# A change to a kernel

A Trainium2 kernel in raw Bass for eight cores. Each change is traced through the code before it is run; then its result is given, and at the end why.

## The reference

~~~python
import jax, jax.numpy as jnp
from jax import lax
import numpy as np
D_MODEL = 2048
BATCH = 8
SEQ = 2048
DEPTH = 4
HEAD_DIM = 128
DIL_GROUPS = ((128, 1), (512, 4), (2048, 16))
HEADS_PER_GROUP = 4
N_ATTN_HEADS = HEADS_PER_GROUP * len(DIL_GROUPS)
ATTN_WIDTH = N_ATTN_HEADS * HEAD_DIM
ATTN_OUT_WIDTH = HEADS_PER_GROUP * HEAD_DIM
BAND_BLOCK = 64
NEG_INF = -1e30
CONV_WIDTH = D_MODEL // 2
CONV_KERNEL = 31
N_MEM = 256
X_HEADS = 4
X_HEAD_DIM = D_MODEL // X_HEADS
D_FF = -(-8 * D_MODEL // (3 * 256)) * 256
IN_WIDTH = 2 * CONV_WIDTH + 3 * ATTN_WIDTH + 2 * D_MODEL
EPS = 1e-6
kernel_name = "hybrid_conformer_dilated_encoder"
def rms_norm(x, g):
    xf = x.astype(jnp.float32)
    y = xf * lax.rsqrt(jnp.mean(xf * xf, axis=-1, keepdims=True) + EPS)
    return (y * g.astype(jnp.float32)).astype(x.dtype)
def layer_norm(x, g, b):
    xf = x.astype(jnp.float32)
    mu = jnp.mean(xf, axis=-1, keepdims=True)
    var = jnp.mean(jnp.square(xf - mu), axis=-1, keepdims=True)
    y = (xf - mu) * lax.rsqrt(var + EPS)
    return (y * g.astype(jnp.float32) + b.astype(jnp.float32)).astype(x.dtype)
def alibi_slopes(n):
    return jnp.exp2(-8.0 * (jnp.arange(n, dtype=jnp.float32) + 1.0) / n)
def conformer_conv_branch(u, w_dw, b_dw, ln_g, ln_b):
    a, gate = jnp.split(u, 2, axis=-1)
    h = a * jax.nn.sigmoid(gate)
    pad = CONV_KERNEL // 2
    h = lax.conv_general_dilated(
        h, w_dw[:, None, :].astype(h.dtype), window_strides=(1,), padding=[(pad, pad)],
        dimension_numbers=("NWC", "WIO", "NWC"), feature_group_count=h.shape[-1]) + b_dw
    h = layer_norm(h, ln_g, ln_b)
    return jax.nn.silu(h)
def dilated_window_attention(q, k, v, window, dilation, slopes):
    B, S, H, Dh = q.shape
    half = window // (2 * dilation)
    L = S // dilation
    nb = -(-L // BAND_BLOCK)
    Lp = nb * BAND_BLOCK
    def to_sub(t):
        return t.reshape(B, L, dilation, H, Dh).transpose(0, 2, 3, 1, 4).astype(jnp.float32)
    qs = jnp.pad(to_sub(q), ((0, 0), (0, 0), (0, 0), (0, Lp - L), (0, 0)))
    kv_pad = ((0, 0), (0, 0), (0, 0), (BAND_BLOCK, Lp - L + BAND_BLOCK), (0, 0))
    kp = jnp.pad(to_sub(k), kv_pad)
    vp = jnp.pad(to_sub(v), kv_pad)
    qb = qs.reshape(B, dilation, H, nb, BAND_BLOCK, Dh)
    def band(t):
        return jnp.concatenate(
            [t[:, :, :, o:o + Lp].reshape(B, dilation, H, nb, BAND_BLOCK, Dh)
             for o in (0, BAND_BLOCK, 2 * BAND_BLOCK)], axis=4)
    kb = band(kp)
    vb = band(vp)
    jq = jnp.arange(Lp).reshape(nb, BAND_BLOCK)
    jk = (jnp.arange(nb)[:, None] * BAND_BLOCK
          + jnp.arange(3 * BAND_BLOCK)[None, :] - BAND_BLOCK)
    rel = jk[:, None, :] - jq[:, :, None]
    valid = (jnp.abs(rel) <= half) & (jk[:, None, :] >= 0) & (jk[:, None, :] < L)
    dist = (dilation * jnp.abs(rel)).astype(jnp.float32)
    s = jnp.einsum("brhnqd,brhnkd->brhnqk", qb, kb) * (Dh ** -0.5)
    s = s - slopes[:, None, None, None] * dist
    s = jnp.where(valid, s, NEG_INF)
    m = jnp.max(s, axis=-1, keepdims=True)
    p = jnp.exp(s - m)
    den = jnp.sum(p, axis=-1, keepdims=True)
    o = jnp.einsum("brhnqk,brhnkd->brhnqd", p, vb) / den
    lse = (m + jnp.log(den))[..., 0]
    o = o.reshape(B, dilation, H, Lp, Dh)[:, :, :, :L].transpose(0, 3, 1, 2, 4).reshape(B, S, H, Dh)
    lse = lse.reshape(B, dilation, H, Lp)[:, :, :, :L].transpose(0, 3, 1, 2).reshape(B, S, H)
    return o, lse
def dilated_mixture_branch(q, k, v):
    B, S, _ = q.shape
    q = q.reshape(B, S, N_ATTN_HEADS, HEAD_DIM)
    k = k.reshape(B, S, N_ATTN_HEADS, HEAD_DIM)
    v = v.reshape(B, S, N_ATTN_HEADS, HEAD_DIM)
    slopes = alibi_slopes(N_ATTN_HEADS)
    outs, lses = [], []
    for g, (window, dilation) in enumerate(DIL_GROUPS):
        hs = slice(g * HEADS_PER_GROUP, (g + 1) * HEADS_PER_GROUP)
        o, lse = dilated_window_attention(q[:, :, hs], k[:, :, hs], v[:, :, hs],
                                          window, dilation, slopes[hs])
        outs.append(o)
        lses.append(lse)
    alpha = jax.nn.softmax(jnp.stack(lses, axis=0), axis=0)
    y = jnp.sum(alpha[..., None] * jnp.stack(outs, axis=0), axis=0)
    return y.reshape(B, S, ATTN_OUT_WIDTH).astype(v.dtype)
def memory_cross_attention(h, memn, w_cq, w_ck, w_cv, w_co):
    B, S, _ = h.shape
    M = memn.shape[1]
    q = (h @ w_cq).reshape(B, S, X_HEADS, X_HEAD_DIM)
    k = (memn @ w_ck).reshape(B, M, X_HEADS, X_HEAD_DIM)
    v = (memn @ w_cv).reshape(B, M, X_HEADS, X_HEAD_DIM)
    s = jnp.einsum("bshd,bmhd->bhsm", q.astype(jnp.float32), k.astype(jnp.float32)) * (X_HEAD_DIM ** -0.5)
    p = jax.nn.softmax(s, axis=-1)
    o = jnp.einsum("bhsm,bmhd->bshd", p, v.astype(jnp.float32)).astype(h.dtype)
    return o.reshape(B, S, D_MODEL) @ w_co
def swiglu_ffn(h, w_gate, w_up, w_down):
    return (jax.nn.silu(h @ w_gate) * (h @ w_up)) @ w_down
def setup_inputs(seed: int = 0) -> dict:
    key = jax.random.key(seed)
    ks = jax.random.split(key, 24)
    f32 = jnp.float32
    def w(k, shape, fan_in):
        return jax.random.normal(k, shape, f32) * (fan_in ** -0.5)
    def gain(k, shape):
        return 1.0 + 0.02 * jax.random.normal(k, shape, f32)
    def bias(k, shape):
        return 0.02 * jax.random.normal(k, shape, f32)
    L = DEPTH
    return {
        "x": jax.random.normal(ks[0], (BATCH, SEQ, D_MODEL), f32),
        "mem": jax.random.normal(ks[1], (BATCH, N_MEM, D_MODEL), f32),
        "w_in": w(ks[2], (L, D_MODEL, IN_WIDTH), D_MODEL),
        "w_dw": w(ks[3], (L, CONV_KERNEL, CONV_WIDTH), CONV_KERNEL),
        "b_dw": bias(ks[4], (L, CONV_WIDTH)),
        "conv_ln_g": gain(ks[5], (L, CONV_WIDTH)),
        "conv_ln_b": bias(ks[6], (L, CONV_WIDTH)),
        "w_conv_out": w(ks[7], (L, CONV_WIDTH, D_MODEL), CONV_WIDTH),
        "w_attn_proj": w(ks[8], (L, ATTN_OUT_WIDTH, D_MODEL), ATTN_OUT_WIDTH),
        "w_o": w(ks[9], (L, D_MODEL, D_MODEL), D_MODEL),
        "g_mix_pre": gain(ks[10], (L, D_MODEL)),
        "g_mix_post": gain(ks[11], (L, D_MODEL)),
        "g_mem": gain(ks[12], (L, D_MODEL)),
        "w_cq": w(ks[13], (L, D_MODEL, D_MODEL), D_MODEL),
        "w_ck": w(ks[14], (L, D_MODEL, D_MODEL), D_MODEL),
        "w_cv": w(ks[15], (L, D_MODEL, D_MODEL), D_MODEL),
        "w_co": w(ks[16], (L, D_MODEL, D_MODEL), D_MODEL),
        "g_x_pre": gain(ks[17], (L, D_MODEL)),
        "g_x_post": gain(ks[18], (L, D_MODEL)),
        "w_ffn_gate": w(ks[19], (L, D_MODEL, D_FF), D_MODEL),
        "w_ffn_up": w(ks[20], (L, D_MODEL, D_FF), D_MODEL),
        "w_ffn_down": w(ks[21], (L, D_FF, D_MODEL), D_FF),
        "g_ffn_pre": gain(ks[22], (L, D_MODEL)),
        "g_ffn_post": gain(ks[23], (L, D_MODEL)),
    }
def reference(x, mem, w_in, w_dw, b_dw, conv_ln_g, conv_ln_b, w_conv_out, w_attn_proj, w_o,
              g_mix_pre, g_mix_post, g_mem, w_cq, w_ck, w_cv, w_co, g_x_pre, g_x_post,
              w_ffn_gate, w_ffn_up, w_ffn_down, g_ffn_pre, g_ffn_post):
    c0 = 2 * CONV_WIDTH
    c1 = c0 + ATTN_WIDTH
    c2 = c1 + ATTN_WIDTH
    c3 = c2 + ATTN_WIDTH
    c4 = c3 + D_MODEL
    for l in range(DEPTH):
        h = rms_norm(x, g_mix_pre[l])
        z = h @ w_in[l]
        u_conv, q, k, v, ga, gb = jnp.split(z, [c0, c1, c2, c3, c4], axis=-1)
        y_conv = conformer_conv_branch(u_conv, w_dw[l], b_dw[l], conv_ln_g[l], conv_ln_b[l]) @ w_conv_out[l]
        y_attn = dilated_mixture_branch(q, k, v) @ w_attn_proj[l]
        merged = jax.nn.sigmoid(ga) * y_conv + jax.nn.sigmoid(gb) * y_attn
        x = x + rms_norm(merged @ w_o[l], g_mix_post[l])
        h = rms_norm(x, g_x_pre[l])
        memn = rms_norm(mem, g_mem[l])
        x = x + rms_norm(memory_cross_attention(h, memn, w_cq[l], w_ck[l], w_cv[l], w_co[l]), g_x_post[l])
        h = rms_norm(x, g_ffn_pre[l])
        x = x + rms_norm(swiglu_ffn(h, w_ffn_gate[l], w_ffn_up[l], w_ffn_down[l]), g_ffn_post[l])
    return x
~~~

## The kernel

This version passes the check below. Parts that the changes do not touch are left out, as marked.

~~~python
import contextlib
import numpy as np
import concourse.bass as bass
import concourse.mybir as mybir
from concourse.bass_utils import run_bass_kernel_spmd
F32 = mybir.dt.float32
BF16 = mybir.dt.bfloat16
AF = mybir.ActivationFunctionType
ALU = mybir.AluOpType
D = 2048
SEQ = 2048
NMEM = 256
# ... lines 13 to 20 left out
class Op:
    __slots__ = ("eng", "fn", "deps", "signal", "val", "is_dma", "sem", "epoch", "extra_wait", "end")
    def __init__(self, eng, fn, is_dma, epoch):
        self.eng = eng
        self.fn = fn
        self.deps = []
        self.signal = is_dma
        self.val = None
        self.is_dma = is_dma
        self.sem = None
        self.epoch = epoch
        self.extra_wait = None
class Sched:
    def __init__(self):
        self.ops = {e: [] for e in ENGS}
        self.last_w = {}
        self.readers = {}
        self.epoch = 0
        self.free = {e: 0.0 for e in ENGS}
        self.dma_free = 0.0
# ... lines 41 to 54 left out
    def time(self, o, dma, us):
# ... lines 56 to 59 left out
        if dma:
# ... lines 61 to 68 left out
    def op(self, eng, fn, reads=(), writes=(), dma=False, us=1.1):
        o = Op(eng, fn, dma, self.epoch)
        deps = {}
        for r in reads:
            w = self.last_w.get(r)
            if w is not None:
                deps[id(w)] = w
        for r in writes:
            w = self.last_w.get(r)
            if w is not None:
                deps[id(w)] = w
            for rd in self.readers.get(r, ()):
                deps[id(rd)] = rd
        for d in deps.values():
            if d is o:
                continue
            if d.eng == "pe" and eng == "pe" and not d.is_dma and not dma:
                continue
            d.signal = True
            o.deps.append(d)
        self.time(o, dma, us)
        for r in writes:
            self.last_w[r] = o
            self.readers[r] = []
        for r in reads:
            self.readers.setdefault(r, []).append(o)
        self.ops[eng].append(o)
        return o
# ... lines 97 to 119 left out
                    o.sem = esem[(e, o.epoch)]
        block = stack.enter_context(nc.Block())
        def replay(e):
            def body(eng):
                seen = {}
                for o in self.ops[e]:
                    waits = []
                    if o.extra_wait is not None:
                        waits.append(o.extra_wait)
                    for d in o.deps:
                        waits.append((d.sem, d.val))
                    for (s, v) in waits:
                        key = id(s)
                        if seen.get(key, 0) >= v:
                            continue
                        seen[key] = v
                        eng.wait_ge(s, v)
                    inst = o.fn(eng)
                    if o.signal:
                        inst.then_inc(o.sem, 16 if o.is_dma else 1)
            return body
        block.tensor(replay("pe"))
        block.scalar(replay("act"))
        block.vector(replay("dve"))
        block.gpsimd(replay("pool"))
        block.sync(replay("sp"))
KB = 1024
NTU = 128
NT = SEQ // NTU
NSLOT = 5
LOOK = 40.0
HA_OFF = 0
RING_OFF = 64 * KB
R0 = RING_OFF + NSLOT * 4 * KB
R_KB = 121
ARENA_BYTES = R0 + R_KB * KB
MM = 0.216
def mask_index(hd, o):
    g = hd // 4
    if g < 2:
# ... lines 160 to 168 stand in the diff
        self.slot = None
class Item:
    __slots__ = ("run", "us", "pieces", "fence")
    def __init__(self, run, us, pieces, fence):
        self.run = run
        self.us = us
        self.pieces = pieces
        self.fence = fence
def O(eng, fn, reads=(), writes=(), dma=False, us=1.1):
    return (eng, fn, reads, writes, dma, us)
class Chain:
    def __init__(self, stages, tag, gates=None):
        self.stages = stages
        self.pos = 0
        self.gates = dict(gates or {})
        self.tag = tag
    def done(self):
        return self.pos >= len(self.stages)
class Background:
    def __init__(self, S):
        self.S = S
        self.chains = []
        self.look = {"act": 3.0, "dve": 3.0, "pool": 3.0, "sp": 2.0, "pe": 0.0}
        self.back = {"act": 4.0, "dve": 5.0, "pool": 6.0, "sp": 4.0, "pe": 0.0}
    def add(self, chain):
        self.chains.append(chain)
        return chain
    def gate(self, c):
        g = c.gates.get(c.pos)
        if g is None:
            return None
        if not g.done():
            return g
        del c.gates[c.pos]
        return None
    def ready(self, c):
        o = c.stages[c.pos][0]
        return self.S.ready(o[2], o[3])
    def issue(self, c):
        for o in c.stages[c.pos]:
# ... lines 209 to 223 left out
    def need(self, tags):
        while True:
            left = [c for c in self.chains if c.tag in tags and not c.done()]
            if not left:
                break
            best = None
            for c in left:
                g = self.gate(c)
                while g is not None:
                    c = g
                    g = self.gate(c)
                r = self.ready(c)
                if best is None or r < best[0]:
                    best = (r, c)
            self.issue(best[1])
        self.chains = [c for c in self.chains if not c.done()]
def build_program(depth=DEPTH):
    nc = bass.Bass("TRN2", target_bir_lowering=False)
    L = depth
    def dram(name, shape, kind, dt=F32):
        return nc.dram_tensor(name, list(shape), dt, kind=kind).ap()
    xT_in = dram("xT", [NT, 128, 16 * NTU], "ExternalInput")
    memT_in = dram("memT", [D, NMEM], "ExternalInput")
    w_in_t = dram("w_in", [L * 84, 128, 16, 128], "ExternalInput")
    w_co_t = dram("w_conv_out", [L * 16, 128, 8, 128], "ExternalInput")
    w_ap_t = dram("w_attn_proj", [L * 16, 128, 4, 128], "ExternalInput")
    w_o_t = dram("w_o", [L * 16, 128, 16, 128], "ExternalInput")
    w_cq_t = dram("w_cq", [L * 16, 128, 16, 128], "ExternalInput")
    w_ck_t = dram("w_ck", [L * 16, 128, 16, 128], "ExternalInput")
    w_cv_t = dram("w_cv", [L * 16, 128, 16, 128], "ExternalInput")
    w_cx_t = dram("w_co", [L * 16, 128, 4, 512], "ExternalInput")
    w_fg_t = dram("w_ffn_gate", [L * 44, 128, 16, 128], "ExternalInput")
    w_fu_t = dram("w_ffn_up", [L * 44, 128, 16, 128], "ExternalInput")
    w_fd_t = dram("w_ffn_down", [L * 16, 128, 44, 128], "ExternalInput")
    NTAP = 8 * NSH * PH
    w_dw_t = dram("w_dw", [L * 8, 128, NTAP + 8], "ExternalInput")
    vecs_in = dram("vecs", [128, L * NV], "ExternalInput")
    mask_in = dram("masks", [128, 29 * 128 + 16], "ExternalInput")
    outT = dram("outT", [NT, 128, 16 * NTU], "ExternalOutput")
    xs = dram("xs_scratch", [NT, 128, 16 * NTU], "Internal")
# ... lines 264 to 269 stand in the diff
    st = contextlib.ExitStack()
    with st:
        arena = st.enter_context(nc.sbuf_tensor("arena", [128, ARENA_BYTES // 2], BF16))
        VEC = st.enter_context(nc.sbuf_tensor("vec", [128, L * NV], F32))
        ONES = st.enter_context(nc.sbuf_tensor("ones", [128, 128], BF16))
        M16 = st.enter_context(nc.sbuf_tensor("m16", [128, 16], BF16))
        IDN = st.enter_context(nc.sbuf_tensor("idn", [128, 128], BF16))
        XST = st.enter_context(nc.sbuf_tensor("xst", [128, 16], F32))
        EPST = st.enter_context(nc.sbuf_tensor("epst", [128, 1], F32))
        PS = st.enter_context(nc.psum_tensor("ps", [128, 4096], F32))
        def banks(b, n, off=0):
            return PS[:, b * 512 + off: b * 512 + off + n]
        def pk(*bs):
            return [("ps", b) for b in bs]
        def keys(off, nbytes):
            return [("A", k) for k in range(off // 512, (off + nbytes - 1) // 512 + 1)]
        def av(off, nbytes, dt=BF16):
            assert off + nbytes <= ARENA_BYTES, (off, nbytes)
            v = arena[:, off // 2: (off + nbytes) // 2]
            if dt == F32:
                v = v.bitcast(F32)
            return v, keys(off, nbytes)
        def rv(off_kb, kb, dt=BF16):
            assert off_kb + kb <= R_KB, (off_kb, kb)
            return av(R0 + int(off_kb * KB), int(kb * KB), dt)
        def rk(off_kb, kb):
            return keys(R0 + int(off_kb * KB), int(kb * KB))
        HA = arena[:, 0: 32768].rearrange("p (c n) -> p c n", c=16)
        def ha_keys(t0=0, t1=SEQ):
            return [("HA", k) for k in range(t0 // NTU, (t1 - 1) // NTU + 1)]
        S.op("sp", lambda e: e.dma_start(out=VEC[:], in_=vecs_in), writes=["vec"], dma=True)
        S.op("dve", lambda e: e.memset(ONES[:], 1.0), writes=["ones"])
        S.op("dve", lambda e: e.memset(EPST[:], EPS), writes=["eps"])
        S.op("pool", lambda e: e.dma_start(out=M16[:], in_=mask_in[:, 28 * 128:28 * 128 + 16]), writes=["m16"], dma=True)
        S.op("pool", lambda e: e.dma_start(out=IDN[:], in_=mask_in[:, 28 * 128 + 16:29 * 128 + 16]), writes=["idn"], dma=True)
        def vec(l, idx, c):
            o = l * NV + idx * 16 + c
            return VEC[:, o:o + 1]
        def cvec(l, idx, cc):
            o = l * NV + 112 + idx * 8 + cc
            return VEC[:, o:o + 1]
        G_MIX_PRE, G_MIX_POST, G_MEM, G_X_PRE, G_X_POST, G_FFN_PRE, G_FFN_POST = range(7)
        BG = Background(S)
        items = []
        def add(run, us=0.0, pieces=(), fence=False):
# ... lines 315 to 321 left out
        def root(ra, src, reads, keys, scale, us):
            return [O("act", lambda e: e.activation(out=ra, in_=src, func=AF.Ln, scale=scale, bias=EPST[:]),
                      reads + ["eps"], keys, us=us + 0.6),
                    O("act", lambda e: e.activation(out=ra, in_=ra, func=AF.Exp, scale=-0.5), keys, keys, us=us)]
        def y_stat(tag, ry):
# ... lines 327 to 333 left out
            return BG.add(Chain([[O("pe", mm, abk + ["ones"], pbs, us=0.5)] + root(ra, banks(6, 1024), pbs, rkk, 1.0 / D, 1.1)], tag))
        def tile_chain(tag, t, buf, yr, l, g_pre, x_src, x_dst, prev, stat, final=False, gain="pool", slot=0, pre=False):
# ... lines 336 to 363 left out
            if not final:
                rxa, rxk = RX[slot]
                ssp = banks(7, NTU, slot % 4 * NTU)
# ... lines 367 to 389 left out
            return BG.add(Chain(stages, tag, gates))
        def ubuf(a_kb, b_kb=None):
            return rv(a_kb, 8, F32), rv(a_kb + 8 if b_kb is None else b_kb, 8, F32)
        def tags(name, t0, t1):
            return {(name, t) for t in range(t0, t1)}
        def evac_y(l, g_post, yi, m, t0, n, b0, ysb, sqb):
# ... lines 396 to 398 left out
            src = banks(b0, n)
# ... lines 400 to 402 left out
            S.op("act", lambda e: e.activation(out=YS[:, 0:n], in_=src, func=AF.Copy, scale=vec(l, g_post, m)),
# ... lines 404 to 406 left out
            if m == 0:
                S.op("act", lambda e: e.activation(out=acc, in_=src, func=AF.Square), reads=pk(*nb), writes=acck)
            else:
                S.op("act", lambda e: e.activation(out=SQ[:, 0:n], in_=src, func=AF.Square), reads=pk(*nb), writes=sqk)
            S.op("act", lambda e: e.dma_start(out=ys[yi][tl:tl + nt, :, m * NTU:(m + 1) * NTU].rearrange("t p n -> p t n"),
                                              in_=YS[:, 0:n].rearrange("p (t n) -> p t n", t=nt)),
                 reads=ysk, writes=[("ys", yi, m, t) for t in range(tl, tl + nt)], dma=True, us=1.8)
            if 0 < m < 15:
                S.op("pool", lambda e: e.tensor_tensor(out=acc, in0=acc, in1=SQ[:, 0:n], op=ALU.add), reads=acck + sqk, writes=acck, us=2.4)
            elif m == 15:
                BG.need({"s1", "s2", "s3"})
# ... lines 418 to 423 left out
        def half_mm(p, rhs_fn, rkeys, kcn, b0, k0=0, ktot=None):
            ktot = kcn if ktot is None else ktot
            wv = p.view
            for q0 in range(0, kcn, 8):
                q1 = min(q0 + 8, kcn)
# ... lines 429 to 434 left out
                S.op("pe", mm, reads=p.keys + rkeys, writes=pk(b0, b0 + 1), us=2 * (q1 - q0) * MM)
                if q1 < kcn:
                    BG.step()
# ... lines 438 to 445 left out
        AO3 = [rv(32 + 8 * i, 8)[0].rearrange("p (c n) -> p c n", c=4) for i in range(2)]
        AOF = rv(32, 16)[0].rearrange("p (h c n) -> p h c n", h=2, c=4)
        MEMN, mn_k = rv(113, 8)
        MEMN3 = MEMN.rearrange("p (c n) -> p c n", c=16)
        KXV, kxv_k = rv(105, 8)
        KXV3 = KXV.rearrange("p (c n) -> p c n", c=16)
        KVST = [rv(101, 2), rv(103, 2)]
        MASK, mask_k = rv(94, 7)
        def mem_norm(l, after):
            MEMF, mf_k = rv(82, 8, F32)
            MSQ, ms_k = rv(90, 4)
            RM, rm_k = rv(94, 0.5, F32)
            M3 = MEMF.rearrange("p (c n) -> p c n", c=16)
            Q3 = MSQ.rearrange("p (c n) -> p c n", c=16)
            prev = after
            for q in range(2):
                qs = slice(q * 128, (q + 1) * 128)
                def ss(e):
                    for c in range(16):
                        i = e.matmul(banks(6, 128), lhsT=ONES[:], rhs=Q3[:, c, :], start=(c == 0), stop=(c == 15))
                    return i
                def mk(h, qs=qs):
                    def f(e):
                        for c in range(8 * h, 8 * h + 8):
                            i = e.scalar_tensor_tensor(out=MEMN3[:, c, qs], in0=M3[:, c, :], scalar=vec(l, G_MEM, c), in1=RM,
                                                       op0=ALU.mult, op1=ALU.mult)
                        return i
                    return [O("dve", f, mf_k + rm_k + ["vec"], mn_k, us=2.9)]
                prev = BG.add(Chain([
                    [O("sp", lambda e, qs=qs: e.dma_start(out=M3, in_=memT_in.rearrange("(c p) n -> p c n", p=128)[:, :, qs]),
                       (), mf_k, True, 4.0)],
                    [O("act", lambda e: e.activation(out=MSQ, in_=MEMF, func=AF.Square), mf_k, ms_k, us=2.0)],
                    [O("pe", ss, ms_k + ["ones"], pk(6), us=0.95)] + root(RM, banks(6, 128), pk(6), rm_k, 1.0 / D, 0.4), mk(0), mk(1)],
                    ("mem", l), {0: prev} if prev is not None else {}))
        def glu_stage(l):
            SIG = [rv(48 + 2 * i, 2) for i in range(2)]
            UST = [rv(52 + 2 * i, 2) for i in range(2)]
            CU = [rv(56 + 4.5 * i, 4.5) for i in range(2)]
            DG = [rv(65 + 5 * i, 5) for i in range(2)]
            CO = [rv(75 + 2 * i, 2) for i in range(2)]
# ... lines 486 to 493 stand in the diff
                us, usk = UST[par]
                def run_g():
                    b0 = next_pair()
                    half_mm(gp, ha_rhs(hf), half_ha(hf), 16, b0)
                    S.op("act", lambda e: e.activation(out=sg, in_=banks(b0, 1024), func=AF.Sigmoid), reads=pk(b0, b0 + 1), writes=sgk)
                def run_a():
                    b1 = next_pair()
                    half_mm(ap_, ha_rhs(hf), half_ha(hf), 16, b1)
                    S.op("dve", lambda e: e.tensor_tensor(
                        out=us.rearrange("p (q a) -> p q a", q=PH), in0=banks(b1, 1024).rearrange("p (a q) -> p q a", q=PH),
                        in1=sg.rearrange("p (a q) -> p q a", q=PH), op=ALU.mult), reads=pk(b1, b1 + 1) + sgk, writes=usk)
                    S.op("sp", lambda e: e.dma_start(out=ud[cc][:, :, hf * 128:(hf + 1) * 128], in_=us.rearrange("p (q a) -> p q a", q=PH)),
                         reads=usk, writes=[("ud", cc, hf)], dma=True)
                add(run_g, 32 * MM, (gp,))
                add(run_a, 32 * MM, (ap_,))
            co_ctr = [0]
            def cu3(cc):
                return CU[cc % 2][0][:, 0:8 * 260].rearrange("p (g a) -> p g a", g=8)
            def conv_load(cc):
                u3, uk = cu3(cc), CU[cc % 2][1]
                w, wk = WT[cc % 2]
                S.op("sp", lambda e: e.dma_start(out=w[:, 0:NTAP + 8], in_=w_dw_t[l * 8 + cc]), writes=wk, dma=True, us=0.7)
                S.op("dve", lambda e: e.memset(u3[:, :, 0:2], 0.0), writes=uk, us=0.1)
                S.op("dve", lambda e: e.memset(u3[:, :, 258:260], 0.0), writes=uk, us=0.1)
                for p in range(PH):
                    S.op("sp", lambda e, p=p: e.dma_start(out=u3[16 * p:16 * (p + 1), :, 2:258],
                                                          in_=ud[cc].rearrange("(g c) q a -> q c g a", c=16)[p]),
                         reads=[("ud", cc, 0), ("ud", cc, 1)] + uk, writes=[("CU", cc % 2, p)], dma=True, us=0.25)
            def conv_taps(cc):
                w, wk = WT[cc % 2]
                nv = 4 * NSH * PH
                for h4 in range(2):
                    dg, dgk = DG[h4]
                    S.op("dve", lambda e, dg=dg, h4=h4: e.tensor_tensor(
                        out=dg.rearrange("p (v c) -> p v c", c=16), in0=M16[:].unsqueeze(1).broadcast_to([128, nv, 16]),
                        in1=w[:, h4 * nv:(h4 + 1) * nv].unsqueeze(2).broadcast_to([128, nv, 16]), op=ALU.mult),
                        reads=["m16"] + wk, writes=dgk, us=2.9)
            def conv_run(cc, h4):
                u3 = cu3(cc)
                ukk = CU[cc % 2][1] + [("CU", cc % 2, p) for p in range(PH)]
# ... lines 534 to 536 left out
                def cmm(e):
                    d4 = dg.rearrange("p (g s m) -> p g s m", g=4, s=NSH)
                    for g in range(4):
                        for s in range(NSH):
                            i = e.matmul(banks(b0, 256, g * 256), lhsT=d4[:, g, s, :],
                                         rhs=u3[:, h4 * 4 + g, s:s + 256], start=(s == 0), stop=(s == NSH - 1))
# ... lines 543 to 550 left out
                for q in range(PH):
                    S.op("sp", lambda e, q=q: e.dma_start(
                        out=cd[cc].rearrange("(g c) q b -> q c g b", c=16)[q][:, 4 * h4:4 * h4 + 4, :],
                        in_=co[16 * q:16 * (q + 1), :].rearrange("p (g b) -> p g b", g=4)),
                        reads=cok, writes=[("cd", cc, h4, q)], dma=True, us=0.15)
# ... lines 556 to 562 left out
            def conv_back(cc):
                for hh in range(2):
                    S.op("sp", lambda e, hh=hh: e.dma_start(
                        out=SC3[hh][:, cc, :], in_=cd[cc][:, 4 * hh:4 * hh + 4, :].rearrange("p q b -> p (q b)")),
                        reads=[("cd", cc, h4, q) for h4 in range(2) for q in range(PH)], writes=sc_keys(hh, cc, cc + 1), dma=True)
            for cc in range(8):
                glu(cc, 0)
            add(lambda: (BG.need(tags("u3", 8, 16) | tags("u0", 8, 16)), mem_norm(l, None)))
# ... lines 571 to 579 left out
        def ln_chains(l):
# ... lines 581 to 612 left out
            prev = BG.add(Chain(stages, ("ln", l)))
            MEAN4 = MEAN.rearrange("p (h q b) -> p h q b", h=2, q=4)
            RSTD4 = RSTD.rearrange("p (h q b) -> p h q b", h=2, q=4)
            for cc in range(8):
# ... lines 617 to 630 left out
                prev = BG.add(Chain([st_[0][0], st_[0][1], st_[1][0], st_[1][1], st_[2][0], st_[2][1]], ("ln", l), {0: prev}))
        def kv_items(l):
            out = []
            pw = {}
            def k_item(m, wt):
                p = Piece(wt[l * 16 + m])
                def f():
                    def mm(e):
                        for kc in range(16):
                            i = e.matmul(banks(7, 256), lhsT=p.view[:, kc, :], rhs=MEMN3[:, kc, :], start=(kc == 0), stop=(kc == 15))
                        return i
                    S.op("pe", mm, reads=p.keys + mn_k, writes=pk(7), us=1.8)
                    S.op("act", lambda e: e.activation(out=KXV3[:, m, :], in_=banks(7, 256), func=AF.Copy), reads=pk(7), writes=kxv_k, us=0.4)
                out.append((f, 8.5 * MM, (p,)))
            def wk_item(c, hp):
                if hp == 0:
                    pw["w"] = Piece(w_cq_t[l * 16 + c], 2)
                p = pw["w"]
                sb, sbk = KVST[c % 2]
                def f():
                    def mm(e):
                        for h in range(2):
                            for dc in range(4):
                                i = e.matmul(banks(7, 256, h * 256), lhsT=p.view[:, 4 * (2 * hp + h) + dc, :],
                                             rhs=KXV3[:, 4 * (2 * hp + h) + dc, :], start=(dc == 0), stop=(dc == 3))
                        return i
                    S.op("pe", mm, reads=p.keys + kxv_k, writes=pk(7), us=0.9)
                    S.op("act", lambda e: e.activation(out=sb[:, hp * 512:(hp + 1) * 512], in_=banks(7, 512), func=AF.Copy,
                                                       scale=vec(l, G_X_PRE, c)), reads=pk(7) + ["vec"], writes=sbk, us=0.7)
                    if hp == 1:
                        S.op("act", lambda e: e.dma_start(out=wk_d[c], in_=sb), reads=sbk, writes=[("wk", c)], dma=True, us=0.8)
                out.append((f, 4.3 * MM, (p,)))
            def vw_item(h, n4, mt):
                if mt == 0:
                    pw["w"] = Piece(w_cx_t[l * 16 + h * 4 + n4], 2)
                p = pw["w"]
                sb, sbk = KVST[n4 % 2]
                def f():
                    def mm(e):
                        for dc in range(4):
                            i = e.matmul(banks(7, 512), lhsT=KXV3[:, 4 * h + dc, mt * 128:(mt + 1) * 128], rhs=p.view[:, dc, :],
                                         start=(dc == 0), stop=(dc == 3))
                        return i
                    S.op("pe", mm, reads=p.keys + kxv_k, writes=pk(7), us=0.9)
                    S.op("act", lambda e: e.activation(out=sb[:, mt * 512:(mt + 1) * 512], in_=banks(7, 512), func=AF.Copy),
                         reads=pk(7), writes=sbk, us=0.65)
                    if mt == 1:
                        S.op("act", lambda e: e.dma_start(out=vw_d[2 * h:2 * h + 2, :, n4 * 512:(n4 + 1) * 512].rearrange("t p n -> p t n"),
                                                          in_=sb.rearrange("p (t n) -> p t n", t=2)),
                             reads=sbk, writes=[("vw", h, n4)], dma=True, us=0.9)
# ... lines 681 to 693 left out
        def attention(l, conv_tail):
# ... lines 695 to 705 left out
            def proj_items(n):
# ... lines 707 to 712 left out
                for (chunk, (dstT, dk)) in ((16 + hd, QT[par]), (28 + hd, KT[par])):
                    p = Piece(w_in_t[l * 84 + chunk], 2)
# ... lines 715 to 730 left out
                pv_ = Piece(w_in_t[l * 84 + 40 + hd], 4)
                for tq in range(4):
                    def itv(tq=tq):
                        def vmm(e):
                            for tl in range(4):
# ... lines 736 to 738 left out
                                for kc in range(16):
                                    i = e.matmul(banks(7, 128, tl * 128),
                                                 lhsT=HA[:, kc, start: start + 127 * d + 1: d],
                                                 rhs=pv_.view[:, kc, :], start=(kc == 0), stop=(kc == 15))
                            return i
                        S.op("pe", vmm, reads=pv_.keys + hk_all, writes=pk(7), us=3.8)
# ... lines 745 to 756 left out
            def attn_items(n):
# ... lines 758 to 767 left out
                for c in range(4):
# ... lines 769 to 798 left out
                    def pv_item(c=c, st_=st_):
# ... lines 800 to 804 left out
                        def pvmm(e):
# ... lines 806 to 813 left out
                            os_ = list(rng_o.keys())
# ... lines 815 to 824 left out
                        if g == 0:
                            BG.need({("ad", c)})
# ... lines 827 to 844 left out
                        if g == 2 and c == 3:
                            for q in range(4):
                                sl = slice(512 * q, 512 * (q + 1))
                                ak, dk_ = acco_k[4 * q:4 * q + 4], accd_k[4 * q:4 * q + 4]
                                BG.add(Chain([
# ... lines 850 to 855 left out
            add(lambda: BG.need({("mem", l)}))
            add(lambda: S.op("pool", lambda e: e.dma_start(out=MASK, in_=mask_in[:, 0:28 * 128]), writes=mask_k, dma=True))
# ... lines 858 to 881 left out
            for n in range(12):
                A = attn_items(n)
                P = proj_items(n + 1) if n + 1 < 12 else []
                for c in range(4):
# ... lines 886 to 895 left out
                    if n == 2 and c == 3:
                        add(lambda: BG.need({("ln", l)}))
# ... lines 898 to 903 left out
            add(lambda: BG.need({("ad", q) for q in range(4)}))
# ... lines 905 to 908 left out
        def gates(l, hf):
            (SGA, sgak), (SGB, sgbk) = SGX
            def proj(src, rhs_fn, rkeys, kcn, after):
                p = Piece(src)
                def run():
                    b = next_pair()
                    half_mm(p, rhs_fn, rkeys, kcn, b)
                    after(b)
                add(run, 2 * kcn * MM, (p,))
            for m in range(16):
                proj(w_in_t[l * 84 + 52 + m], ha_rhs(hf), half_ha(hf), 16, lambda b: S.op(
# ... lines 920 to 923 left out
                proj(w_in_t[l * 84 + 68 + m], ha_rhs(hf), half_ha(hf), 16, lambda b: S.op(
# ... lines 925 to 933 left out
        def out_proj(l, wt, kcn, rhs_fn, rkeys_fn, hf, g_post, yi, ysb, at=None):
            for m in range(16):
                st_ = {}
                parts = [(k0, min(16, kcn - k0)) for k0 in range(0, kcn, 16)]
                for i, (k0, kn) in enumerate(parts):
                    p = Piece(wt[l * 16 + m][:, k0:k0 + kn, :])
                    def run(p=p, k0=k0, kn=kn, i=i, m=m, st_=st_):
                        if i == 0:
                            st_["b"] = next_pair()
                        half_mm(p, rhs_fn, rkeys_fn(k0, kn), kn, st_["b"], k0, kcn)
# ... lines 944 to 947 left out
                if at is not None and m in at:
                    add(at[m])
# ... lines 950 to 958 left out
        def load_wk():
            for q in range(4):
                S.op("sp", lambda e, q=q: e.dma_start(out=X_WK3[:, 4 * q:4 * q + 4, :], in_=wk_d[4 * q:4 * q + 4].rearrange("c p n -> p c n")),
                     reads=[("wk", c) for c in range(4 * q, 4 * q + 4)], writes=rk(8 * q, 8), dma=True, us=3.1)
        X_VB = [ubuf(48), ubuf(64)]
        def load_vw(qs, gates):
            stages = [[O("sp", lambda e, q=q: e.dma_start(out=X_VW3[:, 2 * q:2 * q + 2, :], in_=vw_d[2 * q:2 * q + 2].rearrange("c p n -> p c n")),
                         [("vw", q, n4) for n4 in range(4)], rk(48 + 8 * q, 8), True, 3.1)] for q in qs]
            BG.add(Chain(stages, "vw", gates))
        def cross_half(l, hf, s_end=None, y_at=None):
            SCL = float(512 ** -0.5)
            def s_run(t):
# ... lines 971 to 973 left out
                for q in range(2):
# ... lines 975 to 981 left out
                    if q == 0:
                        if t > 0:
                            n_run(t - 1)
                        BG.step()
# ... lines 986 to 1031 left out
            for t in range(8):
                add(lambda t=t: (BG.need({("u1", 8 * hf + t)}), s_run(t)), 32 * MM)
# ... lines 1034 to 1038 left out
            add(lambda: (BG.need({"vw"}), n_run(7)))
# ... lines 1040 to 1049 left out
        def ffn_up(l, hf, at=None, late=None):
            pieces = [(Piece(w_fg_t[l * 44 + f], 2 if late and f < 2 else 1), Piece(w_fu_t[l * 44 + f], 2 if late and f < 1 else 1))
                      for f in range(44)]
            bk = {}
            def block(p, i, tt):
                if tt == 0:
                    bk[i] = next_pair()
                t0 = hf * 1024 + tt * 512
                for q in range(2):
                    def mm(e, q=q):
                        for kc in range(8 * q, 8 * q + 8):
                            r = e.matmul(banks(bk[i] + tt, 512), lhsT=p.view[:, kc, :], rhs=HA[:, kc, t0:t0 + 512],
                                         start=(kc == 0), stop=(kc == 15))
                        return r
                    S.op("pe", mm, reads=p.keys + ha_keys(t0, t0 + 512), writes=pk(bk[i] + tt), us=8 * MM)
                    if q == 0:
                        BG.step()
            def silu(b, f):
                sg, sgk = F_SG[f % 2]
                S.op("act", lambda e: e.activation(out=sg, in_=banks(b, 1024), func=AF.Silu), reads=pk(b, b + 1), writes=sgk)
            def prod(b, f):
                sg, sgk = F_SG[f % 2]
                S.op("dve", lambda e: e.tensor_tensor(out=ACTH3[:, f, :], in0=banks(b, 1024), in1=sg, op=ALU.mult),
                     reads=pk(b, b + 1) + sgk, writes=rk(2 * f, 2), us=1.3)
            def full(p, f, after):
                def run():
                    b = next_pair()
                    half_mm(p, ha_rhs(hf), half_ha(hf), 16, b)
                    after(b, f)
                add(run, 32 * MM, (p,))
            f0 = 0
            if late is not None:
                first = [(pieces[0][0], 0, silu, 0), (pieces[0][1], 1, prod, 0), (pieces[1][0], 2, silu, 1)]
                for p, i, after, f in first:
                    add(lambda p=p, i=i: block(p, i, 0), 16 * MM, (p,))
                add(late)
                for p, i, after, f in first:
                    add(lambda p=p, i=i, after=after, f=f: (block(p, i, 1), after(bk[i], f)), 16 * MM, (p,))
                full(pieces[1][1], 1, prod)
                f0 = 2
            for f in range(f0, 44):
                if at is not None and f in at:
                    add(at[f])
                full(pieces[f][0], f, silu)
                full(pieces[f][1], f, prod)
# ... lines 1095 to 1100 left out
        def start():
            pv = [None] * 5
            for t, b in zip(range(NT), (0, 1, 2, 3, 4, 0, 1, 2, 0, 1, 2, 0, 1, 2, 0, 1)):
                pv[b] = tile_chain(("u0", t), t, (G_UB + F_UB)[b], (), 0, G_MIX_PRE, xT_in, None, pv[b], None, gain=("pool", "dve")[t % 2], slot=b)
            BG.need(tags("u0", 0, 8))
        add(start)
        for l in range(L):
            last = l == L - 1
# ... lines 1109 to 1115 left out
            def u1a(l=l, xin=xin):
                s = y_stat("s1", RYa)
                pv = None
                for t in range(8):
                    pv = tile_chain(("u1", t), t, ubuf(0), [(0, RYa)], l, G_X_PRE, xin, (xs, "xs"), pv, s, gain=None, slot=3, pre=True)
            add(u1a)
            gates(l, 1)
            out_proj(l, w_o_t, 16, lambda kc, tt: MERG3[:, kc, tt * 512:(tt + 1) * 512], lambda k0, kn: rk(48, 32), 1, G_MIX_POST, 0, M_YSB,
                     at={6: lambda: (BG.need(tags("u1", 0, 8)), load_wk())})
            pst = {}
            def u1b(l=l, xin=xin, pst=pst):
                blocked.update(range(NSLOT))
                s = y_stat("s1", RYb)
                pv = [None] * 4
                for t, b in zip(range(8, 16), (0, 1, 2, 0, 1, 0, 1, 0)):
                    pv[b] = tile_chain(("u1", t), t, (X_UB + X_VB)[b], [(0, RYb)], l, G_X_PRE, xin, None, pv[b], s, gain=None, slot=b)
                load_vw([2, 3, 0, 1], {2: pv[2]})
                pst["x"] = pv
            add(u1b, fence=True)
            def u2a(l=l, pst=pst):
                s = y_stat("s2", RYa)
                pst["w"] = [Chain([[]], "gate"), Chain([[]], "gate")]
                pv = {0: pst["x"][0], 1: pst["x"][1], 2: pst["w"][0], 3: pst["w"][1]}
                for t, b in zip(range(8), (0, 1, 2, 3, 0, 2, 3, 0)):
                    pv[b] = tile_chain(("u2", t), t, (X_UB + X_WB)[b], [(1, RYa)], l, G_FFN_PRE, xs, None, pv[b], s, slot=b)
            def wk_done(pst=pst):
                for c in pst["w"]:
                    c.pos = 1
            def ring_back():
                BG.need({("u2", 1)})
                blocked.difference_update(range(4))
            cross_half(l, 0)
            add(u2a)
            cross_half(l, 1, s_end=wk_done, y_at={6: ring_back})
            add(lambda: (blocked.clear(), BG.need(tags("u2", 0, 4))))
            def u2b(l=l, xin=xin):
                s = y_stat("s2", RYc)
                pv = [None] * 2
                for t in range(8, 16):
                    pv[t % 2] = tile_chain(("u2", t), t, F_UB[t % 2], [(0, RYb), (1, RYc)], l, G_FFN_PRE, xin, (xs, "xs"), pv[t % 2], s, slot=4 + t % 2, pre=True)
            ffn_up(l, 0, at={28: lambda: BG.need(tags("u2", 8, 16))}, late=lambda u2b=u2b: (BG.need(tags("u2", 4, 8)), u2b()))
            ffn_down(l, 0)
            dst = (outT, "out") if last else (xs, "xs")
            def u3(hf, bufs, yr, l=l, last=last, dst=dst):
                s = y_stat("s3", yr[-1][1])
                pv = [None] * len(bufs)
                for t in range(8 * hf, 8 * hf + 8):
# ... lines 1163 to 1169 stand in the diff
                    for t in range(8, 16):
                        S.op("sp", lambda e, t=t: e.dma_start(out=XH[t - 8], in_=xs[t]), reads=[("xs", t)], writes=[("XH", t)], dma=True, us=3.1)
                add(x_early)
            ffn_down(l, 1)
            if not last:
                add(lambda u3=u3: u3(1, G_UB, [(2, RYa)]))
        def end():
            s = y_stat("s3", RYa)
            for t in range(8, 16):
                tile_chain(("u3", t), t, ((XH[t - 8], [("XH", t)]), rv(8 * (t - 8), 8, F32)), [(2, RYa)], L - 1, G_MIX_PRE, None,
                           (outT, "out"), None, s, final=True)
        add(end)
        add(lambda: BG.need(tags("u3", 8, 16)))
        slots = [None] * NSLOT
        ring = [av(RING_OFF + s_ * 4 * KB, 4 * KB) for s_ in range(NSLOT)]
        order = []
        for i, x in enumerate(items):
            for p in x.pieces:
                if p not in order[-8:]:
                    if not any(q is p for q in order[-40:]):
                        order.append(p)
        first_use = {}
        for i, x in enumerate(items):
            for p in x.pieces:
                first_use.setdefault(id(p), i)
        fences = [i for i, x in enumerate(items) if x.fence] + [len(items)]
        nextp = [0]
        def load(p, s_):
            v, k = ring[s_]
            kcn, w = p.src.shape[1], p.src.shape[2]
            p.view = v[:, 0:kcn * w].rearrange("p (k c) -> p k c", k=kcn)
# ... lines 1201 to 1207 stand in the diff
            while nextp[0] < len(order):
                p = order[nextp[0]]
                fu = first_use[id(p)]
                if (fu > fence and fence != len(items)) or (fu > i and cum[fu] - cum[i] > LOOK):
                    break
                free = [(rr[0] + k) % NSLOT for k in range(NSLOT)]
                free = [s_ for s_ in free if s_ not in blocked and (slots[s_] is None or slots[s_].uses == 0)]
                if not free:
                    break
                load(p, free[0])
                rr[0] = free[0] + 1
                nextp[0] += 1
        cum = [0.0]
        for x in items:
            cum.append(cum[-1] + x.us)
        for i, x in enumerate(items):
            prefetch(i)
            for p in x.pieces:
                assert p.slot is not None, i
            x.run()
            for p in x.pieces:
                p.uses -= 1
            BG.step()
        S.op("sp", lambda e: e.nop(), reads=[("out", t) for t in range(NT)])
        S.emit(nc, st)
    return nc
def _tile_w(w):
    Lw, K, N = w.shape
    t = w.reshape(Lw, K // 128, 128, N // 128, 128).transpose(0, 3, 2, 1, 4)
    return np.ascontiguousarray(t).reshape(Lw * (N // 128), 128, K // 128, 128)
def _alibi_masks():
    slopes = np.exp2(-8.0 * (np.arange(12, dtype=np.float64) + 1.0) / 12)
    kk = np.arange(128)[:, None]
    qq = np.arange(128)[None, :]
    out = np.zeros((128, 29 * 128 + 16), np.float32)
    out[:, 28 * 128 + 16:] = np.eye(128, dtype=np.float32)
    out[:, 28 * 128:28 * 128 + 16] = (np.arange(128)[:, None] % 16 == np.arange(16)[None, :]).astype(np.float32)
    dil = (1, 4, 16)
    for hd in range(12):
        g = hd // 4
# ... lines 1248 to 1277 left out
def kernel(**inputs):
    L = DEPTH
# ... lines 1280 to 1306 left out
    res = run_bass_kernel_spmd(_NC_CACHE["nc"], in_maps, core_ids=list(range(8)))
# ... lines 1308 to 1310 left out
~~~

## The check

Each version is built for the chip and then run in the instruction-level simulator with its race detector on. The run must end, and the outputs must be finite and agree with the reference within bounds. A version can fail by a data race, a semaphore race, a deadlock, NaN or inf, wrong values, a read of memory that it has not written, or a refusal by the build. The simulator fills memory that was never written with NaN and refuses most reads of bytes that still belong to an earlier tile. The race detector takes semaphore waits and drains, with what follows from them, as order. Queue order serves between TensorE's matmuls and transposes, except in the row-tile case below; on another engine it does not order a compute instruction's write after an earlier compute instruction's read, whatever the distance. It also counts as data races, when nothing orders them, two engines on one PSUM bank and 32-partition quadrant, reads included; two matmuls from different row tiles of one tiling mode into one bank and quadrant; and two Pool instructions in which different Q7 cores both read or both write the same 16 partitions, the cores being counted from each operand's start partition. A wait on an engine's compute instruction covers its earlier compute instructions. Most reads of SBUF or PSUM bytes last written under another tensor's name are refused, padding included.

## Change 1, to the kernel above

~~~diff
--- before.py
+++ after.py
@@ -160,9 +160,11 @@
         return hd * 3 + (o + 1)
     return 24 + (hd - 8)
 class Piece:
-    __slots__ = ("src", "uses", "view", "keys", "slot")
-    def __init__(self, src, uses=1):
+    __slots__ = ("src", "uses", "view", "keys", "slot", "reads", "us")
+    def __init__(self, src, uses=1, reads=(), us=3.1):
         self.src = src
+        self.reads = list(reads)
+        self.us = us
         self.uses = uses
         self.view = None
         self.keys = None
@@ -264,6 +266,7 @@
     ys = [dram(f"ys{i}_scratch", [NT, 128, 16 * NTU], "Internal") for i in range(3)]
     wk_d = dram("wk_scratch", [16, 128, 1024], "Internal", BF16)
     vw_d = dram("vw_scratch", [8, 128, 2048], "Internal", BF16)
+    wb = dram("wb_scratch", [16, 128, 16, 128], "Internal", BF16)
     ud = dram("u_scratch", [8, 128, PH, 256], "Internal", BF16)
     cd = dram("c_scratch", [8, 128, PH, 256], "Internal", BF16)
     S = Sched()
@@ -486,8 +489,7 @@
             WT = [rv(79 + 1.5 * i, 1.5, F32) for i in range(2)]
             ctr = [0]
             def glu(cc, hf):
-                gp = Piece(w_in_t[l * 84 + 8 + cc])
-                ap_ = Piece(w_in_t[l * 84 + cc])
+                gp, ap_ = [Piece(w_in_t[l * 84 + i]) if l == 0 else Piece(wb[i], 1, [("wb", i)], 1.7) for i in (8 + cc, cc)]
                 par = ctr[0] % 2
                 ctr[0] += 1
                 sg, sgk = SIG[par]
@@ -1163,7 +1165,13 @@
                     b = t % len(bufs)
                     pv[b] = tile_chain(("u3", t), t, bufs[b], yr, min(l + 1, L - 1), G_MIX_PRE, xs, dst, pv[b], s, final=last, slot=(4 if hf == 0 else 0) + b, pre=hf == 0)
             add(lambda u3=u3: u3(0, F_UB, [(1, RYa), (2, RYc)]))
-            ffn_up(l, 1, at={28: lambda: BG.need(tags("u3", 0, 8))})
+            def copy_w(i, l=l):
+                S.op("pool", lambda e: e.dma_start(out=wb[i], in_=w_in_t[(l + 1) * 84 + i]), writes=[("wb", i)], dma=True, us=3.1)
+            at = {28: lambda: BG.need(tags("u3", 0, 8))}
+            if not last:
+                at.update({29 + k: lambda k=k, copy_w=copy_w: copy_w(k) for k in range(15)})
+                at[28] = lambda copy_w=copy_w: (BG.need(tags("u3", 0, 8)), copy_w(15))
+            ffn_up(l, 1, at=at)
             if last:
                 def x_early():
                     S.op("sp", lambda e: e.nop(), writes=ha_keys(), us=0.1)
@@ -1201,7 +1209,7 @@
             p.keys = k[0:kcn * w * 2 // 512]
             p.slot = s_
             slots[s_] = p
-            S.op("pool", lambda e: e.dma_start(out=p.view, in_=p.src), writes=k, dma=True, us=3.1 * kcn * w / 2048)
+            S.op("pool", lambda e: e.dma_start(out=p.view, in_=p.src), reads=p.reads, writes=k, dma=True, us=p.us * kcn * w / 2048)
         rr = [0]
         def prefetch(i):
             fence = next(f for f in fences if f >= i)
~~~

### Trace

1. Hunks in order.
   - `Piece`: gains slots `reads` and `us`, with defaults `()` and 3.1.
   - DRAM: new `wb`, [16,128,16,128] BF16, kind Internal.
   - `glu`: for `l == 0` both pieces still come from `w_in_t`. For later layers they come from `wb[8 + cc]` and `wb[cc]`, with reads `("wb", i)` and us 1.7.
   - Layer loop: new `copy_w`, a Pool DMA from `w_in_t[(l + 1) * 84 + i]` to `wb[i]`. Sixteen calls are placed in `ffn_up(l, 1, at=at)`.
   - `load`: the ring DMA takes `reads=p.reads` and a time of `p.us * kcn * w / 2048`.
   - No PSUM bank, SBUF range or named semaphore is added.

2. `Piece` signature. Older calls such as `Piece(w_cq_t[l * 16 + c], 2)` pass uses as the second positional argument, and it is still second. The new call `Piece(wb[i], 1, [("wb", i)], 1.7)` gives uses 1, reads a one-element list, us 1.7. Both names are in `__slots__`, so the assignments are legal.

3. Which tile goes to which piece? The comprehension runs over `(8 + cc, cc)` and unpacks to `gp, ap_`. The old lines had `gp` from `8 + cc` and `ap_` from `cc`, so gate and value are not swapped. cc = 0 gives wb[8] and wb[0]; cc = 3 gives 11 and 3; cc = 7 gives 15 and 7. Indices 0..15 all lie inside `wb`.

4. Are all sixteen written? The dict comprehension takes k = 0..14 at f = 29..43, and `at[28]` calls `copy_w(15)`. The call passes no `late`, so `f0 = 0` and the loop is `range(0, 44)`; f = 28 and f = 43 are both reached. `at[28]` still begins with `BG.need(tags("u3", 0, 8))`, so the old action is kept.

5. Closures. `lambda k=k, copy_w=copy_w: copy_w(k)` binds k and the function of this layer, and `def copy_w(i, l=l)` binds l at definition. The DMA lambda inside reads i and l of its own call, so running it later in `replay` keeps the values. `add(at[f])` stores a callable that `x.run()` calls with no arguments; every parameter has a default. With l = 0, 1, 2 the sources are tiles 84..99, 168..183, 252..267, and `w_in` has 4 * 84 = 336. Layer 3 is `last`, makes no copies, and nothing follows it.

6. Legality of the copy. Source and destination are both [128,16,128], F32 to BF16. The Trainium skill's page on DMA bandwidth and descriptors allows a cast only on a DMA issued from GpSimd, and the copy is issued on "pool". No PSUM is involved. Each side is a contiguous DRAM tile with a unit-step last dimension, and no destination element is named twice. The later load from `wb` is BF16 to BF16, also on "pool", with no cast needed.

7. Does the ring view still fit? `kcn, w` = 16, 128, so the view takes 16 * 128 * 2 = 4096 bytes, exactly one 4 KB slot, and `p.keys = k[0:8]`. That matches an ordinary `w_in` piece. `writes=k` still covers the whole slot, so the PE readers of the previous piece are dependencies as before.

8. Can a load of `wb[i]` be recorded before its copy? `op` looks up `self.last_w.get(r)` in recording order, so an early load in layer 1 would get no dependency and would read unwritten DRAM. Loads are recorded in `prefetch(i)`, which breaks when `cum[fu] - cum[i] > LOOK`, with LOOK 40. The last copy item, k = 14, precedes the two f = 43 products. Between it and the next layer's first `glu` stand those two at 32 * 0.216 = 6.9 each, and then `ffn_down(l, 1)`. Its body is not printed, but `half_mm` work for 16 output chunks of 44 k-tiles is 16 * 44 * 2 * 0.216 = 304 us of PE time. If the omitted part accounts its items as `run` elsewhere does (`2 * kcn * MM`), the first `glu` piece lies over 300 us past the last copy.

9. Even leaving that sum aside, `order` is filled by item position and `nextp` only advances, so a `glu` piece cannot be loaded before all w_ffn_down pieces. Those number 16 * 3 parts of up to 16 k-tiles, and only NSLOT = 5 slots exist; each slot needs `uses == 0` before reuse. At the last copy item, ring occupancy alone forbids reaching past about five pieces. The suspicion fails on the ring as well as on the time bound.

10. RAW ordering at run time. `copy_w` has `dma=True`, so its `signal` is true, and `last_w[("wb", i)]` is that op. The load puts it in `deps`. The skip in `op` applies only to `d.eng == "pe" and eng == "pe"`, so pool-to-pool stays. `replay` emits `eng.wait_ge(s, v)` before the load. The queue alone would not serve: the skill says two DMAs on one engine are not ordered and that the completion wait is needed. It is present here.

11. WAR on the next round. In layer 1 the copies for layer 2 overwrite `wb`. Readers are the loads of layer 1's `glu` for both halves, registered by `readers.setdefault(r, [])`. Each `glu(cc, hf)` makes its own pieces, and all are placed before `ffn_up(1, 1)`. `copy_w` writes `("wb", i)`, so it depends on the previous copy and on every such load, all DMAs with signals. After it the readers list is reset to `[]`.

12. Could the extra waits close a cycle? Every dependency points to an op recorded earlier, and each queue replays in recorded order. The copies wait for loads hundreds of microseconds old, on the same queue. No later op is ever waited for. The assignment of DMA semaphores and of `extra_wait` lies in omitted lines, so it cannot be judged in detail. The three groups of 16 copies enter the same Pool DMA path that the ring loads use, through the same `S.op`.

13. Does the altered time estimate disturb anything? It feeds `self.time` and so the order in which `BG.step` issues chains. Gates and the last_w/readers tables hold under any such order for the printed accesses; only performance depends on it.

14. Values. The old path cast F32 to BF16 during the ring load; the new one casts the same elements once into `wb` and moves them unchanged. The layout is identical, so the weights seen by `half_mm` are the same.

15. Weighing. No fault is found in the printed lines. The riskiest new access is the ring load of `wb[i]` in layers 1 to 3. It is closed by `reads=p.reads` together with `writes=[("wb", i)]`, given that the copies are recorded first, as steps 8 and 9 show. The residual doubt is the hidden semaphore assignment for Pool DMAs and the DRAM-to-DRAM cast form. The forecast is a pass.

Verdict before the run: it passes the check (chance of passing: 91 in 100).

### Result

The version passed the check. It also gave the right result on a Trainium2 chip.

## Why change 1 passed

A near version produced NaN or inf:

~~~text
NonfiniteError: wb_scratch has 262144 nan elements, 100%
~~~

From that version to this one:

~~~diff
--- before.py
+++ after.py
@@ -1170,5 +1170,5 @@
             at = {28: lambda: BG.need(tags("u3", 0, 8))}
             if not last:
-                at.update({29 + k: lambda k=k, copy_w=copy_w: copy_w(8 + k // 2 if k % 2 == 0 else k // 2) for k in range(15)})
+                at.update({29 + k: lambda k=k, copy_w=copy_w: copy_w(k) for k in range(15)})
                 at[28] = lambda copy_w=copy_w: (BG.need(tags("u3", 0, 8)), copy_w(15))
             ffn_up(l, 1, at=at)
~~~

It could most easily break in which tiles of `wb` are filled before the next layer's `glu` loads them. `glu` reads `wb[8 + cc]` and `wb[cc]` for cc 0 to 7, hence all of 0 to 15. Here `copy_w(k)` for `k in range(15)` writes 0 to 14 and `copy_w(15)` writes the last.

The near version used `8 + k // 2 if k % 2 == 0 else k // 2`. Even k gives 8 to 15, odd k gives 0 to 6, and `copy_w(15)` repeats 15, so `wb[7]` is never written. One tile holds 128 * 16 * 128 = 262144 elements, the message's count, all NaN. The message names only `wb_scratch`; that the tile is `wb[7]` follows from this count of indices, and the reader is likely the layer 1 load for `glu` with cc = 7.

Order holds by a rule in the code: `op` finds a dependency only for a writer already recorded. `writes=[("wb", i)]` and `reads=p.reads` give each load a wait on its copy's completion, which the Trainium skill's page on DMA requires even on one queue. For an unwritten tile `last_w` is empty and no wait arises. The next round's copies take the earlier loads as readers and wait for them.

The trace in hindsight. Step 4 decided it by counting 0 to 14 plus 15, and step 3 supplied the sixteen indices read; steps 8, 10 and 11 closed the order. The figures recompute: 32 * 0.216 = 6.9, 16 * 44 * 2 * 0.216 = 304, and tiles 84..99, 168..183 and 252..267. Steps 8 and 9 lean on the left-out body of `ffn_down`, step 11 on left-out calls of `glu` for the second half, and step 12 on the left-out semaphore assignment, as it says. The simulator pass settles those doubts for the simulator. The right result on the chip also shows that the F32 to BF16 copy from DRAM to DRAM works there.

To carry over. When weights are staged through a scratch tensor by copies spread over loop positions, list the indices written, including any special case, against the indices read. Then check that each copy is recorded before the load that must wait for it.
